# A change to a kernel

A Trainium2 kernel in raw Bass. Each change is traced through the code before it is run; then its result is given, and at the end why.

## The inputs

From the reference program:

~~~python
D_MODEL = 1024
BATCH = 1
SEQ = 256
DEPTH = 2
DEC_BATCH = 8
DEC_SEQ = 8
PAST_LEN = 1024
PAGE_SIZE = 128
N_EVEN = (DEPTH + 1) // 2
N_ODD = DEPTH // 2
D_A = D_MODEL // 2
DH_A = 64
H_A = D_A // DH_A
R_DECAY = 64
R_ICLR = 64
R_GATE = 128
A_PROJ = 3 * D_A + R_DECAY + R_ICLR + R_GATE
GN_EPS = 64e-5
D_B = D_MODEL // 2
H_B = 4
C_B = D_B // H_B
CHUNK = 128
D_C = D_MODEL // 2
H_C = 8
DH_C = D_C // H_C
CONV_W = 4
LRU_C = 8.0
D_D = D_MODEL // 2
H_D = 8
DH_D = D_D // H_D
DILATED = ((128, 1), (512, 4), (2048, 16))
WINDOW_MAX = 2048
ATT_BLOCK = 128
N_BUCKETS = 32
BUCKET_MAX_DIST = WINDOW_MAX
NEG_BIG = -1e30
N_GROUPS = 4
EXP_PER_GROUP = 4
N_EXPERTS = N_GROUPS * EXP_PER_GROUP
TOP_K_INNER = 2
D_EXPERT = 512
NORM_EPS = 1e-6
kernel_name = 'hybrid_rwkv7_gmlp_rglru_dilated_hmoe_step'
~~~

The reference program's inputs, by name, type and shape:

~~~text
x_prompt: float32 [1, 256, 1024]
x_sample: float32 [8, 8, 1024]
state_wkv: float32 [1, 8, 8, 64, 64]
state_shift: float32 [1, 8, 1792]
state_conv: float32 [1, 8, 3, 512]
state_rglru: float32 [1, 8, 512]
cache_k: float32 [1, 8, 1024, 8, 64]
cache_v: float32 [1, 8, 1024, 8, 64]
norm_mix: float32 [2, 1024]
norm_ffn: float32 [2, 1024]
norm_final: float32 [1024]
w_in_even: float32 [1, 1024, 2816]
w_out_even: float32 [1, 1024, 1024]
shift_mu: float32 [1, 1792]
decay_w0: float32 [1, 512]
decay_up: float32 [1, 64, 512]
iclr_a0: float32 [1, 512]
iclr_up: float32 [1, 64, 512]
gate_up: float32 [1, 128, 512]
key_k: float32 [1, 512]
key_a: float32 [1, 512]
bonus_r_k: float32 [1, 8, 64]
lnx_g: float32 [1, 512]
lnx_b: float32 [1, 512]
sgu_norm_g: float32 [1, 512]
sgu_norm_b: float32 [1, 512]
sgu_w: float32 [1, 4, 128, 128]
sgu_b: float32 [1, 4, 128]
w_in_odd: float32 [1, 1024, 2560]
w_out_odd: float32 [1, 1024, 1024]
conv_w: float32 [1, 4, 512]
conv_b: float32 [1, 512]
rgate_w: float32 [1, 8, 64, 64]
rgate_b: float32 [1, 512]
igate_w: float32 [1, 8, 64, 64]
igate_b: float32 [1, 512]
lru_lambda: float32 [1, 512]
rel_bias: float32 [32, 8]
router_group_w: float32 [2, 1024, 4]
router_group_b: float32 [2, 4]
router_expert_w: float32 [2, 1024, 16]
router_expert_b: float32 [2, 16]
exp_w_gate: float32 [2, 16, 1024, 512]
exp_w_up: float32 [2, 16, 1024, 512]
exp_w_down: float32 [2, 16, 512, 1024]
~~~

## The kernel

This version passes the check below. Parts that the changes do not touch are left out, as marked.

~~~python
from collections import namedtuple
from contextlib import ExitStack
import concourse.bass as bass
from concourse import mybir
F32 = mybir.dt.float32
F32R = mybir.dt.float32r
ALU = mybir.AluOpType
ACT = mybir.ActivationFunctionType
AX = mybir.AxisListType.X
P = 128
D = 1024
KT = D // P
# ... lines 13 to 18 left out
NE = 16
# ... lines 20 to 28 left out
MOE_CHUNKS = NE * EXPERT_CHUNKS
# ... lines 30 to 34 left out
AT_IN1 = AT_MOE0 + MOE_CHUNKS
AT_OUT1 = AT_IN1 + IN1_CHUNKS
AT_MOE1 = AT_OUT1 + OUT_CHUNKS
STREAM = AT_MOE1 + MOE_CHUNKS
# ... lines 39 to 50 left out
    at, out = 0, {}
# ... lines 52 to 83 left out
    return max(at for at in PHASES if at <= c)
# ... lines 85 to 101 left out
def decoder_layers(nc, ins, outs, stop=None):
    with ExitStack() as ctx:
# ... lines 104 to 106 left out
        def S(name):
            if name not in made:
                made[name] = ctx.enter_context(nc.semaphore(name))
            return made[name]
# ... lines 111 to 119 left out
        small = sb("small", [P, 380])
# ... lines 121 to 139 left out
        y_parts = overlay("y_parts", 20096, [P, 2, D], F32R)
# ... lines 141 to 163 left out
        lt = small[:, 0:60].rearrange("p (a b) -> p a b", a=3)
        ra = small[:, 60:120].rearrange("p (a b) -> p a b", a=3)
        rb = small[:, 120:180].rearrange("p (a b) -> p a b", a=3)
        rc = small[:, 180:240].rearrange("p (a b) -> p a b", a=3)
        rs = small[:, 288:324].rearrange("p (a b) -> p a b", a=12)
        eps_norm = small[:, 324:325]
        eps_gn = small[:, 325:326]
# ... lines 171 to 185 left out
        def heads_of(at, n=64, low=False):
            v = w_space[:, at:at + 8 * n] if low else arena[:, at:at + 8 * n]
            return v.rearrange("p (s t) -> p s t", s=8)
        def work_set(at, low=False):
# ... lines 190 to 204 left out
        w_end = small[:, 330:378].rearrange("p (a b) -> p a b", a=HT)
# ... lines 206 to 208 left out
        roots, rinv = small[:, 60:87], small[:, 87:114]
        gn_root, gn_rinv = small[:, 114:138], small[:, 138:162]
        mu_left, key_left, zero = small[:, 162:176], small[:, 176:180], small[:, 326:327]
        gates_rstd = state_flat[:, 192:243].rearrange("p (a b) -> p a b", a=3)
        gates_tok, rstd_tok = gates_rstd[:, :, 0:16], gates_rstd[:, :, 16:17]
        sums_sq = state_flat[:, 243:249].rearrange("p (h a) -> p h a", h=2)
        rms_base, rms_root = state_flat[:, 249:252], state_flat[:, 252:255]
# ... lines 216 to 250 left out
        def tile_product(eng, bank, slot, m, x_hi, x_lo, follow=False):
# ... lines 252 to 261 left out
        def norm_act(eng, i, split, ready=None, between=None):
# ... lines 263 to 271 left out
        def norm_root(eng, i):
            eng.wait_ge(S("norm_ms"), i + 1)
            eng.activation(s_root, ps[:, 2 if i == 2 else 0, 0:T], ACT.Sqrt, bias=eps_norm, scale=1.0 / D).then_inc(S("norm_root"), 1)
# ... lines 275 to 305 left out
        def dense_products(eng, at):
# ... lines 307 to 326 left out
            def down(c, e, it=None):
                eng.wait_ge(S("hid_lo_made"), e + 1 + (0 if it is None else it))
                for half in range(2):
                    chunk_ready(c + half, it)
                    for m in range(HT):
                        if half and (e + 1) % NE:
                            eng.wait_ge(S("down_added"), 2 * HT * e + m + 1 + (0 if it is None else 2 * HT * it))
                        elif half:
                            eng.wait_ge(S("final_added"), KT * (e // NE) + m + 1)
                        mm = half_product(eng, 4 + m, W_RING + (c - at + half) % 2, m, hid_hi, hid_lo, 0, True, True)
                        mm.then_inc(S("tile_done"), 1)
            return gate, up, down
# ... lines 339 to 379 left out
        def moe_pe(eng, layer, at, rest=lambda begun: None):
# ... lines 381 to 406 left out
        def dense_pe(eng, layer, at):
            ni, e0 = 1 + 2 * layer, NE * layer
            gate, up, down = dense_products(eng, at)
# ... lines 410 to 426 left out
            with eng.Fori(0, NE - 1) as it:
                gate(at + 4, e0 + 1, it)
                down(at + 6, e0, it)
                up(at + 8, e0 + 1, it)
            down(at + MOE_CHUNKS - 2, e0 + NE - 1)
            if layer:
                eng.wait_ge(S("final_added"), 2 * KT)
                for n in range(2):
                    for i in range(3):
                        turn_rows(eng, i, n, True).then_inc(S("rows_done"), 1)
            for name, n in (("turned_route", 4), ("gathered", 8), ("hid_turned", NE), ("moved", 32)):
                eng.sem_inc(S(name), n)
        def moe_act(eng, layer, at):
            first, second = HALF_BANKS[layer]
            if layer:
                tensor_did(eng, "s_out3")
                eng.activation(small[:, 327:328], eps_norm, ACT.Sqrt)
# ... lines 444 to 448 left out
            def squared(n):
                a, b = TOKEN_TILES[n % 3]
                eng.wait_ge(S("x_turned"), 6 * layer + n + 1)
                eng.activation(tok_lo[n // 3][0:b - a, n % 3, :], ps[0:b - a, first[n % 3], :], ACT.Square, accum_out=sums_sq[0:b - a, n // 3, n % 3:n % 3 + 1])\
                   .then_inc(S("squared"), 1)
# ... lines 454 to 457 left out
            for n in range(3):
                squared(n)
# ... lines 460 to 468 left out
            for n in range(3, 6):
                squared(n)
            eng.wait_ge(S("rms_base"), layer + 1)
            for i, (a, b) in enumerate(TOKEN_TILES):
                eng.wait_ge(S("squared"), 6 * layer + 4 + i)
                eng.activation(rms_root[0:b - a, i:i + 1], sums_sq[0:b - a, 1, i:i + 1], ACT.Sqrt, bias=rms_base[0:b - a, i:i + 1], scale=1.0 / D)\
# ... lines 475 to 487 left out
        def dense_split_hi(eng, at, c, it=None):
# ... lines 489 to 492 left out
        def dense_split_lo(eng, at, c, it=None):
# ... lines 494 to 533 left out
        def front_dve(eng, layer, at, i):
# ... lines 535 to 540 left out
            elif i == HT + 1:
                for n in range(3):
                    token_low(eng, layer, n)
                eng.wait_ge(S("squared"), 6 * layer + 3)
                eng.tensor_scalar(rms_base, sums_sq[:, 0, :], 1.0 / D, 1e-6, ALU.mult, ALU.add).then_inc(S("rms_base"), 1)
# ... lines 546 to 553 left out
        def moe_dve(eng, layer, at):
# ... lines 555 to 562 left out
            next_reads(eng, eng.reciprocal(rstd_tok, rms_root.unsqueeze(2)))
            raw_tok, bias = ps[:, second[0], 0:60].rearrange("p (a b) -> p a b", a=3), ps[:, second[0], 64:84]
            eng.tensor_tensor(lt[:, 0:2, :], raw_tok[:, 0:2, :], rstd_tok[:, 0:2, :].broadcast_to((P, 2, 20)), ALU.mult)
            next_reads(eng, eng.tensor_tensor(lt[0:64, 2, :], raw_tok[0:64, 2, :], rstd_tok[0:64, 2, :].broadcast_to((64, 20)), ALU.mult))
# ... lines 567 to 633 left out
        def dense_dve(eng, layer, at):
# ... lines 635 to 652 left out
            def add_down(e, it=None, c=None):
                done = "down_added" if it is not None else "final_added"
                for m in range(2 * HT):
                    more = 0 if it is None else 2 * HT * it
                    eng.wait_ge(S("tile_done"), tile(at + MOE_CHUNKS - 2 if it is None else at + 6, m) + (0 if it is None else EXPERT_TILES * it))
# ... lines 658 to 690 left out
        flag = small[:, 378:379].bitcast(mybir.dt.int32)
        tok_hi = overlay("tok_hi", 0, [P, 3, D], F32R)
# ... lines 693 to 710 left out
        LAST_DOWN = AT_MOE0 + MOE_CHUNKS - 1
# ... lines 712 to 719 left out
        final_w, y_rows = overlay("final_w", 0, [P, D], F32)[:, :], overlay("y_rows", D, [P, 3, D], F32)[:, :, :]
        def turn_rows(eng, i, n, stop=False):
            a, b = TOKEN_TILES[i]
            for k in range(HT):
                mm = eng.matmul(ps[0:b - a, FINAL_BANK[i][n], P * k:P * k + P], xt[:, HT * n + k, a:b], ident, start=(k == 0),
                                stop=(stop and k == HT - 1), skip_group_check=True)
            return mm
        def expert_chunk(at, e):
            return at + (EXPERT_CHUNKS * e - 2 if e else 0)
        def sorted_pe(eng, layer, at):
# ... lines 730 to 752 left out
            def down(c, e, between=None, halves=(0, 1), at_k={}):
                hh, hl = hid_parts(layer, e)
                eng.wait_ge(S("hid_lo_made"), e0 + e + 1)
                for n in halves:
                    if e % 4 == 0 and 4 * layer + e // 4:
                        eng.wait_ge(S("y_kept"), 2 * (4 * layer + e // 4 - 1) + n + 1)
                    if c + n == LAST_DOWN:
                        eng.wait_ge(S("last_parts"), 2)
                    else:
                        eng.wait_ge(S("w_lo_made"), c + n + 1)
                    hi, lo = (v(W_SLOT[c + n]).rearrange("p (k n) -> p k n", k=4) for v in (hi_slot, lo_slot))
                    out = ps[:, DOWN_BANK + n, :]
                    for k in range(HT):
                        if (n, k) in at_k:
                            at_k[n, k]()
                        if c + n == LAST_DOWN and k == 2:
                            eng.wait_ge(S("w_lo_made"), AT_IN1 + 1)
                        eng.matmul(out, hh[:, k, :], hi[:, k, :], start=(e % 4 == 0 and k == 0), stop=False)
                        eng.matmul(out, hh[:, k, :], lo[:, k, :], start=False, stop=False)
                        mm = eng.matmul(out, hl[:, k, :], hi[:, k, :], start=False, stop=(e % 4 == 3 and k == HT - 1))
                    mm.then_inc(S("tile_done"), 4)
                    if n == 0 and between is not None:
                        between()
            def gather():
                def part(k, i):
                    a, b = TOKEN_TILES[i]
                    cols = slice(P * k, P * k + P)
                    eng.matmul(ps[:, k, :], tok_hi[0:b - a, i, cols], select_r[0:b - a, i, :], start=(i == 0), stop=False)
                    mm = eng.matmul(ps[:, k, :], tok_lo[k // HT][0:b - a, i, P * (k % HT):P * (k % HT) + P], select_r[0:b - a, i, :], start=False, stop=(i == 2))
                    if i == 2:
                        mm.then_inc(S("gathered"), 1)
                eng.wait_ge(S("tok_low"), 6 * layer + 6)
                for i in range(3):
                    eng.wait_ge(S("select_made"), 3 * layer + i + 1)
                    for k in range(HT):
                        part(k, i)
                for k in range(HT, KT):
                    for i in range(3):
                        part(k, i)
            def scatter(q, ks):
                for k in ks:
                    eng.wait_ge(S("y_kept"), 2 * (4 * layer + q) + k // 4 + 1)
                    if k >= 3 and q == 3:
                        eng.wait_ge(S("final_added"), KT * layer + k - 2)
                    elif k >= 3:
                        eng.wait_ge(S("down_added"), 2 * HT * e0 + 32 * q + 4 * (k - 2))
                    out = ps[:, MOVE_BANK + k % 3, 0:T]
                    eng.matmul(out, y_hi[:, P * k:P * k + P], slot_rows[q], start=True, stop=False)
                    eng.matmul(out, y_lo[:, P * k:P * k + P], slot_rows[q], start=False, stop=True).then_inc(S("moved"), 1)
            def place_rows(g):
                bank = ROUTE_BANK[g]
                eng.wait_ge(S("x_lo_made"), KT * layer + bank + 1)
                eng.wait_ge(S("gates_tok"), layer + 1)
                for i, (a, b) in enumerate(TOKEN_TILES):
                    eng.transpose(ps[:, bank, a:b], select[0:b - a, i, g, :], ident[0:b - a, 0:b - a])
                for i, (a, b) in enumerate(TOKEN_TILES):
                    mm = eng.matmul(ps[:, bank, T:PG], select[0:b - a, i, g, :], gates_rstd[0:b - a, i, :], start=(i == 0), stop=(i == 2))
                mm.then_inc(S("turned_route"), 1)
            gather()
            place_rows(0)
            for e in range(NE):
                q, i = e // 4, e % 4
                c = expert_chunk(at, e)
                if e0 + e:
                    eng.wait_ge(S("silu_made"), HT * (e0 + e))
                product(c, q, GATE_BANK, (lambda: turn(e - 1)) if e else None)
                late = layer == 0 and e == NE - 1
                if e:
                    down(c + 2, e - 1, halves=(0,) if late else (0, 1))
                if e0 + e:
                    eng.wait_ge(S("hid_made"), e0 + e)
                if e == 0:
                    eng.wait_ge(S("route_kept"), 4 * layer + 1)
                product(c + (4 if e else 2), q, UP_BANK, (lambda: place_rows(e + 1)) if e < 3 else None)
                if q and i < 3:
                    scatter(q - 1, SCATTERED[i + 1])
            if layer == 0:
                down(at + MOE_CHUNKS - 6, NE - 2, halves=(1,), at_k={(1, 2): lambda: turn(NE - 1)})
                def scatter_first():
                    eng.wait_ge(S("down_added"), 2 * HT * e0 + 96)
                    scatter(3, range(3))
                down(at + MOE_CHUNKS - 2, NE - 1, at_k={(1, 3): scatter_first})
                scatter(3, range(3, 6))
                eng.wait_ge(S("w_lo_made"), AT_IN1 + 1)
                for k in range(KT):
                    first_tiles(eng, k)
                    if k < 2:
                        scatter(3, (6 + k,))
            else:
                eng.wait_ge(S("down_added"), 2 * HT * e0 + 96)
                for i, n in ((0, 0), (0, 1), (1, 0)):
                    turn_rows(eng, i, n)
# ... lines 845 to 858 stand in the diff
            e0 = NE * layer
            def hid_split(e):
                eng.wait_ge(S("hid_turned"), e0 + e + 1)
                eng.activation(hid_parts(layer, e)[0], ps[:, TURN_BANK, :].rearrange("p (k n) -> p k n", k=HT), ACT.Copy).then_inc(S("hid_hi_made"), 1)
            def y_keep(q, half):
                c = expert_chunk(at, 4 * q + 4) + 2 if q < 3 else at + MOE_CHUNKS - 2
                eng.wait_ge(S("tile_done"), tiles_through(c + half))
                if q and half == 0:
                    eng.wait_ge(S("moved"), 32 * layer + 8 * q)
                eng.activation(y_hi[:, 512 * half:512 * half + 512], ps[:, DOWN_BANK + half, :], ACT.Copy).then_inc(S("y_hi_kept"), 1)
            def gathered_hi(k):
                eng.wait_ge(S("gathered"), KT * layer + k + 1)
                eng.activation(x_hi[k], ps[:, k, :], ACT.Identity, bias=zero, scale=par(f"norm_ffn{layer}", k)).then_inc(S("x_hi_made"), 1)
            def route_kept(g):
                eng.wait_ge(S("turned_route"), 4 * layer + g + 1)
                eng.activation(slot_rows[g], ps[:, ROUTE_BANK[g], 0:T], ACT.Copy)
                eng.activation(slot_gates[:, g, :], ps[:, ROUTE_BANK[g], T:PG], ACT.Copy).then_inc(S("route_kept"), 1)
            split_hi(eng, at + 2)
            group_exp(eng, layer)
            for k in range(4):
                gathered_hi(k)
            pair_exp(eng, layer)
            for k in range(4, KT):
                gathered_hi(k)
            route_kept(0)
            split_hi(eng, at + 3)
            for e in range(NE):
                q, i = e // 4, e % 4
                c = expert_chunk(at, e)
                if e:
                    hid_split(e - 1)
                last = at + MOE_CHUNKS
                todo = [n for n in range(c + 4, c + (10 if e else 8)) if n < last]
                if layer == 0 and e == NE - 1:
                    todo[3] = AT_IN1
                for n in todo[0:1]:
                    split_hi(eng, n)
                eng.wait_ge(S("tile_done"), tiles_through(c + 1))
                if i == 0:
                    eng.wait_ge(S("route_kept"), 4 * layer + q + 1)
                eng.activation(h_tok_hid, ps[:, GATE_BANK, :], ACT.Silu, scale=slot_gates[:, q, NE:NE + 1]).then_inc(S("silu_made"), HT)
                for n in todo[1:3]:
                    split_hi(eng, n)
                if q and i == 0:
                    y_keep(q - 1, 0)
                    y_keep(q - 1, 1)
                for n in todo[3:4]:
                    split_hi(eng, n)
                for n in todo[4:]:
                    split_hi(eng, n)
                if e < 3:
# ... lines 910 to 916 stand in the diff
                hi, raw_ = hi_slot(W_SLOT[LAST_DOWN]), raw_chunk(LAST_DOWN)
                eng.wait_ge(S(f"raw_loaded{RAW_SLOT[LAST_DOWN]}"), 16 * RAW_LOADS[LAST_DOWN])
                eng.wait_ge(S("tile_done"), tiles_through(LAST_DOWN - 2))
                eng.activation(last_half(hi, 0), last_half(raw_, 0), ACT.Copy).then_inc(S("last_parts"), 1)
                eng.activation(last_half(hi, 1), last_half(raw_, 1), ACT.Copy).then_inc(S("w_hi_made"), 1)
                y_keep(3, 0)
                mix1_raw_hi(eng, 0)
                y_keep(3, 1)
                for k in range(1, KT):
                    mix1_raw_hi(eng, k)
            for name, n in (("norm_sq", 4), ("norm_root", 1), ("norm_hi", 2), ("gates_ch", 1), ("gate_rows", NE)):
                eng.sem_inc(S(name), n)
        def sorted_dve(eng, layer, at):
            e0 = NE * layer
            def hid_split(e):
                eng.wait_ge(S("hid_hi_made"), e0 + e + 1)
                hi, lo = hid_parts(layer, e)
                eng.tensor_tensor(lo, ps[:, TURN_BANK, :].rearrange("p (k n) -> p k n", k=HT), hi, ALU.subtract).then_inc(S("hid_lo_made"), 1)
            def add(q, ks):
                for k in ks:
                    eng.wait_ge(S("moved"), 32 * layer + 8 * q + k + 1)
                    mm = eng.tensor_tensor(xt[:, k, :], xt[:, k, :], ps[:, MOVE_BANK + k % 3, 0:T], ALU.add)
                    if q < 3:
                        mm.then_inc(S("down_added"), 4)
                    else:
                        mm.then_inc(S("final_added"), 1)
            def y_keep_lo(q, half):
                eng.wait_ge(S("y_hi_kept"), 2 * (4 * layer + q) + half + 1)
                cols = slice(512 * half, 512 * half + 512)
                eng.tensor_tensor(y_lo[:, cols], ps[:, DOWN_BANK + half, :], y_hi[:, cols], ALU.subtract).then_inc(S("y_kept"), 1)
            def gathered_lo(k):
                eng.wait_ge(S("x_hi_made"), KT * layer + k + 1)
                eng.scalar_tensor_tensor(x_lo[k], ps[:, k, :], par(f"norm_ffn{layer}", k), x_hi[k], ALU.mult, ALU.subtract).then_inc(S("x_lo_made"), 1)
            eng.sem_inc(S("gated"), NE)
            expert_choice(eng, layer)
            for k in range(4):
                gathered_lo(k)
            expert_gates(eng, layer)
            eng.tensor_tensor(gates_tok, gates_tok, rstd_tok.broadcast_to((P, 3, 16)), ALU.mult).then_inc(S("gates_tok"), 1)
            for k in range(4, KT):
                gathered_lo(k)
            split_lo(eng, at + 2)
            split_lo(eng, at + 3)
            for e in range(NE):
                q, i = e // 4, e % 4
                c = expert_chunk(at, e)
                if e:
                    hid_split(e - 1)
                if q:
                    add(q - 1, SCATTERED[i])
                last = at + MOE_CHUNKS
                todo = [n for n in range(c + 4, c + (10 if e else 8)) if n < last]
                if layer == 0 and e == NE - 1:
                    todo[3:4] = []
                ahead = 5 if e else 2
                for n in todo[0:ahead][0:3]:
                    split_lo(eng, n)
                if q and i == 0:
                    y_keep_lo(q - 1, 0)
                    y_keep_lo(q - 1, 1)
                for n in todo[3:ahead]:
                    split_lo(eng, n)
                if e == NE - 1 and layer == 0:
                    eng.wait_ge(S("w_hi_made"), AT_IN1)
                    eng.tensor_tensor(lo_slot(W_SLOT[AT_IN1]), raw_chunk(AT_IN1), hi_slot(W_SLOT[AT_IN1]), ALU.subtract).then_inc(S("w_lo_made"), 1)
                if i == 0:
                    eng.wait_ge(S("route_kept"), 4 * layer + q + 1)
                eng.wait_ge(S("silu_made"), HT * (e0 + e + 1))
                eng.wait_ge(S("tile_done"), tiles_through(c + (3 if e == 0 else 4 if layer == 0 and e == NE - 1 else 5)))
                eng.scalar_tensor_tensor(h_tok_hid, h_tok_hid, slot_gates[:, q, e:e + 1], ps[:, UP_BANK, :], ALU.mult, ALU.mult).then_inc(S("hid_made"), 1)
                for n in todo[ahead:]:
                    split_lo(eng, n)
            hid_split(NE - 1)
            if layer == 0:
                hi, lo, raw_ = hi_slot(W_SLOT[LAST_DOWN]), lo_slot(W_SLOT[LAST_DOWN]), raw_chunk(LAST_DOWN)
                eng.wait_ge(S("last_parts"), 1)
                eng.tensor_tensor(last_half(lo, 0), last_half(raw_, 0), last_half(hi, 0), ALU.subtract).then_inc(S("last_parts"), 1)
                eng.wait_ge(S("w_hi_made"), AT_IN1 + 1)
                eng.tensor_tensor(last_half(lo, 1), last_half(raw_, 1), last_half(hi, 1), ALU.subtract).then_inc(S("w_lo_made"), 1)
                y_keep_lo(3, 0)
                add(3, range(3))
                mix1_raw_lo(eng, 0)
                y_keep_lo(3, 1)
                for k in range(3, KT):
                    add(3, (k,))
                    mix1_raw_lo(eng, k - 2)
                for k in range(KT - 2, KT):
                    mix1_raw_lo(eng, k)
            else:
                y_keep_lo(3, 0)
                y_keep_lo(3, 1)
                eng.sem_inc(S("final_added"), KT)
            eng.sem_inc(S("down_added"), 32)
            for name, n in (("norm_rstd", 1), ("norm_h", KT), ("norm_lo", 2)):
                eng.sem_inc(S(name), n)
        sq_left = [overlay(f"sq_left{n}", 6144 - LOW + 512 * n, [P, 512], F32)[:, :] for n in range(6)]
        def final_rows(n):
            a, b = TOKEN_TILES[n % 3]
            return b - a, ps[0:b - a, FINAL_BANK[n % 3][n // 3], :], y_rows[0:b - a, n % 3, 512 * (n // 3):512 * (n // 3) + 512]
        def final_act(eng):
            def root(i):
                m = final_rows(i)[0]
                eng.wait_ge(S("rms_base"), 3)
# ... lines 1020 to 1051 stand in the diff
                if i % 2 == 0:
                    eng.wait_ge(S("w_lo_made"), c + 1)
                if i >= 8:
                    eng.wait_ge(S(f"{n}_taken"), i - 7)
                mm = tile_product(eng, i % 8, W_SLOT[c], i % 2, h_hi, h_lo)
                mm.then_inc(S("tile_done"), 1)
        def out_proj_act(eng, at, done=0):
            for c in range(done, OUT_CHUNKS):
                split_hi(eng, at + c)
        def out_proj_dve(eng, n, at, done=0):
            for c in range(done, 2):
                split_lo(eng, at + c)
            for i in range(KT):
                eng.wait_ge(S("tile_done"), tile(at, i))
                eng.tensor_tensor(xt[:, i, :], xt[:, i, :], ps[:, i, 0:T], ALU.add).then_inc(S(f"{n}_taken"), 1)
                if i in (1, 3):
                    split_lo(eng, at + 2 + i // 2)
                front_dve(eng, 1, AT_MOE1, i)
        R_T, K_T, V_T = xs[:, 0:4, :], xs[:, 4:8, :], xs[:, 8:12, :]
        flat = lambda v: v.rearrange("p a b -> p (a b)")
        def prompt_sample(v, lead=0):
            return v[:, 0:TP], v[:, TP:T].rearrange("p (b s) -> p b s", b=NB)
        IN0_BANK = [n % 4 for n in range(2 * IN0_CHUNKS)]
        MIXED = [sum(i < A_TILES for i in IN0_ORDER[:n + 1]) for n in range(2 * IN0_CHUNKS)]
        K_MIXED, R_MIXED, V_MIXED = 6, 10, 14
        SPANS = ((0, 0), (P, 0), (T - P, 64))
        def mix0_act(eng):
            eng.wait_ge(S("constants_set"), 2)
            for q in range(4):
                eng.wait_ge(S(f"x_loaded{q // 2}"), 16)
                eng.activation(squares(0)[:, 2 * q:2 * q + 2, :], xt[:, 2 * q:2 * q + 2, :], ACT.Square).then_inc(S("norm_sq"), 1)
            split_hi(eng, AT_IN0)
            norm_root(eng, 0)
            split_hi(eng, AT_IN0 + 1)
            norm_split_hi(eng, 0)
            eng.wait_ge(S("small_loaded"), 16 * 7)
            eng.wait_ge(S("mix0_vector"), MIX0_VECTOR["left_made"])
            def lora_in():
                eng.wait_ge(S("shift_mixed"), 1)
                eng.activation(xs[0:64, 12, :], xs[0:64, 12, :], ACT.Tanh).then_inc(S("lora_in"), 1)
            def gate_in():
                eng.wait_ge(S("shift_mixed"), 2)
                eng.activation(xs[:, 13, :], xs[:, 13, :], ACT.Sigmoid).then_inc(S("lora_in"), 1)
            def sgu_squares():
                eng.wait_ge(S("mix0_vector"), MIX0_VECTOR["sgu_centred"])
                eng.activation(sq_gv, gv, ACT.Square).then_inc(S("sgu_sq"), 1)
            def decay():
                for j in range(HT):
                    eng.wait_ge(S("lora_done"), j + 1)
                    eng.activation(s1[:, j, :], ps[:, 4 + j, 0:T], ACT.Sigmoid, bias=par("decay_w0", j)).then_inc(S("decay_sig"), 1)
            def iclr():
                for j in range(HT):
                    eng.wait_ge(S("lora_done"), HT + j + 1)
                    eng.activation(s4[:, j, :], ps[:, 4 + j, 0:T], ACT.Sigmoid, bias=par("iclr_a0", j)).then_inc(S("iclr_made"), 1)
            def key_squares():
                for j in range(HT):
                    eng.wait_ge(S("shift_mixed"), K_MIXED - HT + j + 1)
                    eng.activation(s6[:, j, :], K_T[:, j, :], ACT.Square, scale=par("key_k", j)).then_inc(S("kk_sq"), 1)
            def key_factor():
                eng.wait_ge(S("iclr_made"), HT)
                for j in range(HT):
                    eng.activation(s5[:, j, :], s4[:, j, :], ACT.Identity, bias=key_left[:, j:j + 1], scale=par("key_a", j)).then_inc(S("key_factor"), 1)
            def roots_made():
                eng.wait_ge(S("mix0_vector"), MIX0_VECTOR["roots_in"])
                eng.activation(roots, roots, ACT.Sqrt).then_inc(S("roots_made"), 1)
            def decays(i):
                eng.wait_ge(S("mix0_vector"), MIX0_VECTOR["log_prev"])
                to, src, scale = ((s3, s2, -0.6065306597126334), (s1, s1, -0.6065306597126334), (s2, s2, 0.6065306597126334))[i]
                eng.activation(to, src, ACT.Exp, scale=scale).then_inc(S("decays_made"), 1)
            def vn_shifted():
                eng.wait_ge(S("mix0_vector"), MIX0_VECTOR["vn_scaled"])
                for j in range(HT):
                    eng.activation(gv[:, j, :], gv[:, j, :], ACT.Identity, bias=par("sgu_b", j)).then_inc(S("vn_made"), 1)
            def vn_rows():
                for i in range(3):
                    eng.wait_ge(S("vn_turned"), i + 1)
                    n = P if i < 2 else TS
                    eng.activation(vn_tok[0:n, i, :], ps[0:n, 5 + i, :], ACT.Copy).then_inc(S("vn_tok_made"), 1)
            def bonus_kept():
                eng.wait_ge(S("mix0_vector"), MIX0_VECTOR["reads_made"])
# ... lines 1132 to 1173 left out
            eng.activation(gn_root, ps[:, 0, 0:24], ACT.Sqrt, bias=eps_gn, scale=1.0 / 64).then_inc(S("gn_root"), 1)
# ... lines 1175 to 1177 left out
        def mix0_dve(eng):
            eng.memset(small[:, 0:60], 0.0).then_inc(S("constants_set"), 1)
            eng.memset(zero, 0.0)
            eng.memset(eps_norm, 1e-6)
# ... lines 1182 to 1493 left out
        def wkv_pe(eng):
# ... lines 1495 to 1516 left out
            def turn_rows(bank, high, low):
                for j in range(HT):
                    eng.transpose(ps[:, bank, P * j:P * j + P], high[:, j, T - P:T], ident)
                for j in range(HT):
                    mm = eng.transpose(ps[0:TS, bank, P * j:P * j + P], low[:, j, TP:T], ident)
                mm.then_inc(S("wkv_product2"), 1)
# ... lines 1523 to 1672 left out
            turn_rows(7, V_T, V_T)
# ... lines 1674 to 1693 left out
            turn_rows(5, K_T, s4)
# ... lines 1695 to 1993 left out
        def mix1_act(eng):
            eng.activation(small[:, 327:328], eps_norm, ACT.Sqrt)
# ... lines 1996 to 2093 left out
            eng.activation(lru_m, lru_m, ACT.Sqrt, scale=0.25).then_inc(S("mix1_scalar"), 1)
# ... lines 2095 to 2543 left out
                out1_rows(eng, i, (0, 1, 2, 3), False, True).then_inc(S("tile_done"), 1)
            for i in range(HT, KT):
                out1_rows(eng, i, range(KT), True, True).then_inc(S("tile_done"), 1)
                front_pe(eng, 1, i)
        def out1_rows(eng, i, ks, start, stop):
            c = AT_OUT1 + i // 2
            if i == 2 and not stop:
                vector_did(eng, "out_lo")
            else:
                eng.wait_ge(S("w_lo_made"), c + 1)
            hi, lo = (v(W_SLOT[c]).rearrange("p (m k n) -> p m k n", m=2, k=KT) for v in (hi_slot, lo_slot))
            out = ps[:, i, 0:T]
            for k in ks:
                y_hi_, y_lo_ = (attn_hi[:, k - HT, :], attn_lo[:, k - HT, :]) if k >= HT else (h_hi[:, k, :], h_lo[:, k, :])
                eng.matmul(out, hi[:, i % 2, k, :], y_hi_, start=(start and k == ks[0]), stop=False)
                eng.matmul(out, hi[:, i % 2, k, :], y_lo_, start=False, stop=False)
                mm = eng.matmul(out, lo[:, i % 2, k, :], y_hi_, start=False, stop=(stop and k == ks[-1]))
            return mm
        def mix1_pool(eng):
            eng.wait_ge(S("bias_loaded"), 64)
            eng.wait_ge(S("norm_lo"), 6)
            for h in range(8):
                eng.tensor_tensor(bias_p[:, h, :], bias_p[:, h, :], count_p, ALU.add)
            eng.tensor_tensor(bias_s, bias_s, count_s, ALU.add).then_inc(S("biases_made"), 1)
        @block.sync
        def _(eng):
            for q in range(2):
                eng.dma_start(xt[:, 4 * q:4 * q + 4, :], ins["x"][:, 4 * q:4 * q + 4, :]).then_inc(S(f"x_loaded{q}"), 16)
            eng.dma_start(consts[:, 0:2 * P], ins["consts"][:, 0:2 * P]).then_inc(S("norm_loaded"), 16)
            eng.dma_start(params[:, :], ins["params"]).then_inc(S("norm_loaded"), 16)
            for c in range(2):
                load_chunk(eng, c)
            for to, name in ((router[:, :, :, :], "router"), (shift0, "shift0"), (lora, "lora"), (sw, "sgu_w"), (sw8, "sgu_w8")):
                eng.dma_start(to, ins[name]).then_inc(S("small_loaded"), 16)
            eng.dma_start(consts[:, 2 * P:NCONST], ins["consts"][:, 2 * P:NCONST]).then_inc(S("small_loaded"), 16)
            eng.dma_start(sbias, ins["sgu_bias"].broadcast_to((P, HT, T))).then_inc(S("small_loaded"), 16)
            for c in range(2, RAW_RING):
                load_chunk(eng, c)
            eng.dma_start(swkv, ins["wkv0"]).then_inc(S("wkv0_loaded"), 16)
            for c in range(RAW_RING, AT_MOE0 + RAW_RING):
                load_chunk(eng, c)
            eng.wait_ge(S("out0_taken"), 1)
            eng.wait_ge(S("states_stored"), 32)
            for c in range(AT_MOE0 + RAW_RING, AT_IN1 + RAW_RING):
                load_chunk(eng, c)
            eng.wait_ge(S("tile_done"), tiles_through(AT_IN1 - 1))
            eng.wait_ge(S("w_lo_made"), AT_IN1 + 1)
            for to, name in ((lru_w, "lru_gates"), (conv0, "conv0"), (lru0, "lru0")):
                eng.dma_start(to, ins[name]).then_inc(S("lru_loaded"), 16)
            for to, name in ((bias_p, "bias_prompt"), (bias_s, "bias_sample")):
                eng.dma_start(to, ins[name]).then_inc(S("bias_loaded"), 16)
            for n in KV_LOADS[0:4]:
                load_kv(eng, n)
            for to, name in ((count_p, "count_prompt"), (count_s, "count_sample")):
                eng.dma_start(to, ins[name]).then_inc(S("bias_loaded"), 16)
            load_chunk(eng, AT_IN1 + RAW_RING)
            for n in KV_LOADS[4:6]:
                load_kv(eng, n)
            for c in range(AT_IN1 + RAW_RING + 1, AT_IN1 + 9):
                load_chunk(eng, c)
            for n in KV_LOADS[6:10]:
                load_kv(eng, n)
            load_chunk(eng, AT_IN1 + 9)
            for n in KV_LOADS[10:14]:
                load_kv(eng, n)
            load_chunk(eng, AT_OUT1 + 2)
            for n in KV_LOADS[14:18]:
                load_kv(eng, n)
            load_chunk(eng, AT_OUT1)
            for n in KV_LOADS[18:26]:
                load_kv(eng, n)
            load_chunk(eng, AT_OUT1 + 1)
            for n in KV_LOADS[26:]:
                load_kv(eng, n)
            for c in range(AT_OUT1 + RAW_RING, AT_MOE1 + RAW_RING):
                load_chunk(eng, c)
            eng.wait_ge(S("out1_taken"), 1)
            for c in range(AT_MOE1 + RAW_RING, STREAM):
                load_chunk(eng, c)
            for name, n in (("gathered", 2 * KT), ("route_kept", 8), ("gated", 2 * NE)):
# ... lines 2624 to 2631 stand in the diff
        def _(eng):
            mix0_act(eng)
            out_proj_act(eng, AT_OUT0, 2)
            moe_act(eng, 0, AT_MOE0)
            mix1_act(eng)
            out_proj_act(eng, AT_OUT1, 2)
            moe_act(eng, 1, AT_MOE1)
            final_act(eng)
        @block.vector
        def _(eng):
            mix0_dve(eng)
            moe_dve(eng, 0, AT_MOE0)
            mix1_dve(eng)
            out_proj_dve(eng, "out1", AT_OUT1, 2)
            moe_dve(eng, 1, AT_MOE1)
            final_dve(eng)
        @block.tensor
        def _(eng):
            mix0_pe(eng)
            def second_layer(begun):
                mix1_pe(eng, begun)
                moe_pe(eng, 1, AT_MOE1)
            moe_pe(eng, 0, AT_MOE0, second_layer)
        @block.gpsimd
        def _(eng):
            eng.memset(hid_hi[:, 0, :].bitcast(F32), 1.0).then_inc(S("warm_set"), 1)
            eng.wait_ge(S("norm_loaded"), 32)
            eng.wait_ge(S("small_loaded"), 16 * 7)
            rows, at = router[:, :, :, :].rearrange("p l k n -> p (l k) n"), PCOL["norm_ffn0"][0]
            eng.tensor_tensor(rows, rows, params[:, at:at + 2 * KT].unsqueeze(2).broadcast_to((P, 2 * KT, 20)), ALU.mult).then_inc(S("router_scaled"), 1)
            eng.wait_ge(S("vn_made"), HT)
            eng.dma_start(outs["chunk_v"], gv[:, :, TP:T]).then_inc(S("chunk_v_stored"), 16)
            eng.wait_ge(S("in0_taken"), IN0_ORDER.index(A_TILES - 3) + 1)
            eng.dma_start(outs["shift"], shift_out).then_inc(S("shift_stored"), 16)
            eng.wait_ge(S("state_made"), 5)
            eng.dma_start(outs["wkv_p"], state[:, :, :]).then_inc(S("states_stored"), 16)
            eng.wait_ge(S("sample_state"), HT)
            eng.wait_ge(S("states_stored"), 16)
            eng.dma_start(outs["wkv_s"], swkv).then_inc(S("states_stored"), 16)
            mix1_pool(eng)
            eng.wait_ge(S("in1_taken"), V_DONE)
            eng.dma_start(outs["value"], v1).then_inc(S("value_stored"), 16)
            eng.dma_start(outs["key"], k1).then_inc(S("rows_stored"), 16)
            eng.wait_ge(S("mix1_vector"), MIX1_VECTOR["xc_made"])
            eng.dma_start(outs["conv"], conv_out).then_inc(S("rows_stored"), 16)
            eng.wait_ge(S("mix1_vector"), MIX1_VECTOR["lru_kept"])
            eng.dma_start(outs["lru"], lru_out).then_inc(S("rows_stored"), 16)
            eng.wait_ge(S("rows_stored"), 48)
            for name, n in (("value_stored", 16), ("chunk_v_stored", 16), ("shift_stored", 16), ("states_stored", 32)):
                eng.wait_ge(S(name), n)
def lay_consts():
    import numpy as np
    c = np.zeros((P, NCONST), np.float32)
    def put(name, a):
        at, n = CCOL[name]
        c[:a.shape[0], at:at + n] = a
    i, j = np.arange(64)[:, None], np.arange(64)[None, :]
    twice = lambda a: np.concatenate([a, a], 0).astype(np.float32)
    block = lambda n: (i // n) == (j // n)
    put("ident", np.eye(P))
    put("ones", np.ones((P, P)))
    put("head_ones", np.kron(np.eye(2), np.ones((64, 64))))
    t = np.arange(T)
    starts = np.where(t < TP, t % C == 0, (t - TP) % NS == 0)
    put("reset", np.broadcast_to(1.0 - starts, (P, T)))
    put("mask_prompt", twice(np.concatenate([i < j, i <= j], 1)))
    put("mask_sample", twice(np.concatenate([(i < j) & block(8), (i <= j) & block(8)], 1)))
    put("diag8", twice((i < j) & block(8)))
    put("low8", twice((i > j) & block(8)))
    put("low16", twice((i > j) & block(16) & ~block(8)))
    put("low32", twice((i > j) & block(32) & ~block(16)))
    put("low64", twice((i > j) & ~block(32)))
    put("eye64", twice(i == j))
    put("own_batch", twice(np.arange(TS)[:, None] // NS == np.arange(NB)[None]))
    ii, jj = np.arange(P)[:, None], np.arange(P)[None]
    put("tri", (ii <= jj).astype(np.float32))
    put("first", np.broadcast_to(np.concatenate([4.0 - np.arange(4), 16.0 - np.arange(16)]), (P, 20)))
    r = np.arange(P)
    same = ((r // 64)[:, None] == np.arange(16)[None] // 8) & ((r % 8)[:, None] == np.arange(16)[None] % 8)
    put("same_query", np.concatenate([same & ((r // 32) % 2 == jp)[:, None] for jp in range(2)], 1))
# ... lines 2712 to 2723 left out
def lay_out(inputs):
# ... lines 2725 to 2729 left out
    x = np.concatenate([g["x_prompt"].reshape(TP, D), g["x_sample"].reshape(TS, D)], 0)
# ... lines 2731 to 2736 left out
    place(AT_IN0, g["w_in_even"][0].reshape(D, 2 * IN0_CHUNKS, P)[:, list(IN0_ORDER)].reshape(D, -1), 2)
    place(AT_OUT0, g["w_out_even"][0], 2)
    place(AT_IN1, g["w_in_odd"][0].reshape(D, 2 * IN1_CHUNKS, P)[:, list(IN1_ORDER)].reshape(D, -1), 2)
    place(AT_OUT1, g["w_out_odd"][0], 2)
    for layer, at in enumerate((AT_MOE0, AT_MOE1)):
        for e in range(NE):
# ... lines 2743 to 2746 left out
            d = at + MOE_CHUNKS - 2 if e == NE - 1 else at + EXPERT_CHUNKS * (e + 1)
# ... lines 2748 to 2753 left out
        at, n = PCOL[name]
# ... lines 2755 to 2768 left out
    a["final_w"] = g["norm_final"].reshape(1, D)
# ... lines 2770 to 2804 left out
OUTS = {"y": (P, 3, D), "shift": (P, A_TILES, 9), "wkv_p": (P, HT, 64), "wkv_s": (P, HT, NB, 64), "chunk_v": (P, HT, TS),
        "conv": (P, HT, 27), "lru": (P, HT, 9), "key": (P, HT, T), "value": (P, HT, T)}
def gather(o):
    rows = lambda v: v.transpose(2, 1, 0).reshape(v.shape[2], -1)
    y = o["y"].transpose(1, 0, 2).reshape(3 * P, D)[:T]
# ... lines 2810 to 2814 left out
    return (y[None, :TP], y[TP:].reshape(NB, NS, D), wkv_p, shift[None, :1], conv[None, None, :3], lru[None, :1],
# ... lines 2816 to 2829 left out
~~~

## The check

Each version is built for the chip and then run in the instruction-level simulator with its race detector on. The run must end, and the outputs must be finite and agree with the reference within bounds. A version can fail by a data race, a semaphore race, a deadlock, NaN or inf, wrong values, a read of memory that it has not written, or a refusal by the build. The simulator fills memory that was never written with NaN and refuses most reads of bytes that still belong to an earlier tile.

## Change 1, to the kernel above

~~~diff
--- before.py
+++ after.py
@@ -845,14 +845,15 @@
                 turn(NE - 1)
                 for i, n in ((1, 1), (2, 0)):
                     turn_rows(eng, i, n)
-                down(at + MOE_CHUNKS - 2, NE - 1, lambda: turn_rows(eng, 2, 1))
-                for n in range(2):
+                def last_rows(n):
                     eng.wait_ge(S("y_kept"), 2 * (4 * layer + 3) + n + 1)
                     cols = slice(512 * n, 512 * n + 512)
                     for i, (a, b) in enumerate(TOKEN_TILES):
                         out = ps[0:b - a, FINAL_BANK[i][n], :]
                         eng.matmul(out, slot_rows[3][:, a:b], y_hi[:, cols], start=False, stop=False, skip_group_check=True)
                         eng.matmul(out, slot_rows[3][:, a:b], y_lo[:, cols], start=False, stop=True, skip_group_check=True).then_inc(S("rows_done"), 1)
+                down(at + MOE_CHUNKS - 2, NE - 1, lambda: turn_rows(eng, 2, 1), at_k={(1, 3): lambda: last_rows(0)})
+                last_rows(1)
             for name, n in (("norm_ms", 1), ("gates_back", 1), ("gate_bc", NE)):
                 eng.sem_inc(S(name), n)
         def sorted_act(eng, layer, at):
@@ -910,7 +911,6 @@
                     route_kept(e + 1)
             hid_split(NE - 1)
             if layer:
-                eng.activation(small[:, 327:328], eps_norm, ACT.Sqrt)
                 y_keep(3, 0)
                 y_keep(3, 1)
             else:
@@ -1020,32 +1020,43 @@
                 eng.wait_ge(S("squared"), 16 + i)
                 eng.activation(rms_root[0:m, i:i + 1], sums_sq[0:m, 1, i:i + 1], ACT.Sqrt, bias=rms_base[0:m, i:i + 1], scale=1.0 / D)\
                    .then_inc(S("rms_root"), 1)
+            eng.activation(small[:, 327:328], eps_norm, ACT.Sqrt)
             for n in range(6):
                 m, row, _ = final_rows(n)
                 eng.wait_ge(S("rows_done"), n + 1)
                 eng.activation(sq_left[n][0:m, :], row, ACT.Square, accum_out=sums_sq[0:m, n // 3, n % 3:n % 3 + 1]).then_inc(S("squared"), 1)
-            for i in range(3):
-                root(i)
-            for i in range(3):
+                if n > 2:
+                    root(n - 3)
+            for i in range(2):
                 m, _, out = final_rows(3 + i)
                 eng.wait_ge(S("final_weighted"), 4 + i)
                 eng.wait_ge(S("final_rstd"), i + 1)
                 eng.activation(out, out, ACT.Identity, bias=zero[0:m, :], scale=rstd_tok[0:m, i, :]).then_inc(S("y_second"), 1)
         def final_dve(eng):
             eng.wait_ge(S("final_w_loaded"), 16)
-            for n in range(6):
+            def weighted(n):
                 m, row, out = final_rows(n)
                 eng.wait_ge(S("squared"), 13 + n)
                 eng.tensor_tensor(out, row, final_w[0:m, 512 * (n // 3):512 * (n // 3) + 512], ALU.mult).then_inc(S("final_weighted"), 1)
-                if n == 2:
-                    eng.tensor_scalar(rms_base, sums_sq[:, 0, :], 1.0 / D, 1e-6, ALU.mult, ALU.add).then_inc(S("rms_base"), 1)
-            for i in range(3):
+            def scaled_first(i):
                 m, _, out = final_rows(i)
                 eng.wait_ge(S("rms_root"), 7 + i)
                 eng.reciprocal(rstd_tok[0:m, i, :], rms_root[0:m, i:i + 1]).then_inc(S("final_rstd"), 1)
                 eng.wait_ge(S("final_rstd"), i + 1)
                 eng.wait_ge(S("final_weighted"), i + 1)
                 eng.tensor_scalar(out, out, rstd_tok[0:m, i, :], None, ALU.mult).then_inc(S("y_scaled"), 1)
+            for n in range(3):
+                weighted(n)
+            eng.wait_ge(S("squared"), 15)
+            eng.tensor_scalar(rms_base, sums_sq[:, 0, :], 1.0 / D, 1e-6, ALU.mult, ALU.add).then_inc(S("rms_base"), 1)
+            weighted(3)
+            scaled_first(0)
+            weighted(4)
+            scaled_first(1)
+            scaled_first(2)
+            m, row, out = final_rows(5)
+            eng.wait_ge(S("squared"), 18)
+            eng.scalar_tensor_tensor(out, row, rstd_tok[0:m, 2, :], final_w[0:m, 512:1024], ALU.mult, ALU.mult).then_inc(S("y_scaled"), 1)
         def project_pe(eng, n, at, chunks):
             for i in range(2 * chunks):
                 c = at + i // 2
@@ -2624,8 +2635,9 @@
                 eng.wait_ge(S(name), n)
             eng.dma_start(final_w, ins["final_w"].broadcast_to((P, D))).then_inc(S("final_w_loaded"), 16)
             for i, (a, b) in enumerate(TOKEN_TILES):
-                eng.wait_ge(S("y_scaled"), i + 1)
-                eng.wait_ge(S("y_second"), i + 1)
+                eng.wait_ge(S("y_scaled"), i + 1 if i < 2 else 4)
+                if i < 2:
+                    eng.wait_ge(S("y_second"), i + 1)
                 eng.dma_start(outs["y"][0:b - a, i, :], y_rows[0:b - a, i, :]).then_inc(S("y_stored"), 16)
             eng.wait_ge(S("y_stored"), 48)
         @block.scalar
~~~

### Trace

1. The diff, hunk by hunk.
- `sorted_pe`, layer 1 tail: the loop over `n` becomes `last_rows(n)`. `last_rows(0)` is called inside the last `down`, at half 1, k = 3, and `last_rows(1)` after it. Touched: `y_kept`, `rows_done`, `slot_rows[3]`, `y_hi`, `y_lo`, banks `FINAL_BANK[i][n]`.
- `sorted_act`: the dummy Sqrt into `small[:, 327:328]` is removed.
- `final_act`: the dummy Sqrt is added, `root(n - 3)` follows each Square with n > 2, and the second-half scaling covers i = 0, 1 only.
- `final_dve`: split into `weighted` and `scaled_first`, interleaved. Row tile 2's second half is one `scalar_tensor_tensor` that increments `y_scaled`.
- `block.sync`: the store of tile 2 waits `y_scaled` ≥ 4 and not `y_second`.

2. Can PE block for ever at `last_rows(0)`? Its wait is `2 * (4 * layer + 3) + n + 1` = 15 on `y_kept`. Layer 0 gives 8 increments and layer 1's q = 0..2 give 6, so the count is 14 and number 15 is `y_keep_lo(3, 0)`. That needs `y_hi_kept` ≥ 15 from ACT's `y_keep(3, 0)`. `y_keep(3, 0)` waits `tiles_through(c)`, which half 0 reaches with `mm.then_inc(S("tile_done"), 4)` before half 1 begins. It also waits `moved` ≥ 32 + 24 = 56; layer 0 supplies 32 and layer 1's three scatters 8 each. None of this needs half 1. On DVE only `hid_split(NE - 1)` stands in front, and it had to finish before `down` passed `hid_lo_made`. The wait resolves.

3. Does ACT's `y_keep(3, 1)` form a cycle? It waits half 1's `tile_done`, which PE issues after `last_rows(0)`; that needs only `y_keep(3, 0)`, earlier on ACT. DVE's `y_keep_lo(3, 1)` is likewise after (3, 0). `last_rows(1)` waits 16, which both supply. No cycle.

4. Is the accumulation state right? `turn_rows` opens each bank with `start=(k == 0)`. (0,0), (0,1), (1,0), then (1,1), (2,0), stand before `down`. (2,1) is `between`, run after half 0. So all three `FINAL_BANK[i][0]` banks are seeded before `last_rows(0)`, and (2,1) before `last_rows(1)`. The added matmuls have `start=False`, so they clear nothing.

The values of `FINAL_BANK` and `DOWN_BANK` are left out. The new risk would be one of `FINAL_BANK[i][0]` equal to `DOWN_BANK + 1`. Those three banks are seeded before half 1, and half 1 of expert 15 continues a group begun at e = 12 (`start=(e % 4 == 0 and k == 0)`), so a seed there would already have cleared its bits in the passing kernel. `DOWN_BANK` holds the same group's half 0 until its evacuation, and the seeds of the n = 0 banks precede half 0 as well. The banks must be disjoint. The Trainium skill's PSUM page says a `start` clears bits only over its own bank and the quadrants written, so the open group in `DOWN_BANK + 1` keeps its partial sum across the interruption. Layer 0's `scatter_first` interrupts at the same (1, 3) with matmuls to other banks, so an open group there is accepted by the simulator.

5. What do the moved matmuls read? `slot_rows[3][:, a:b]`, and columns 0:512 of `y_hi` and `y_lo`. ACT's and DVE's (3, 1) writes go to columns 512:1024, so they do not overlap even if concurrent. `y_kept` = 15 covers the low write directly and the high write through `y_hi_kept`. `slot_rows[3]` was written by `route_kept(3)` during e = 2, before ACT's later `silu_made` signals that PE waited for.

6. Is `rows_done` now early enough to let ACT overwrite weights still in use? `last_rows(0)` raises it to 3 before half 1 ends, and `final_act` writes `sq_left[n]`, an overlay. On ACT, `y_keep(3, 1)` stands before `final_act` and waits half 1's `tile_done`, so the first Square still follows every `down` matmul. DVE's first write to `y_rows` waits `squared` ≥ 13 and follows too. This order is a real wait, not queue order.

7. `final_act`, run by hand. `squared` starts at 12.
- n = 0: waits `rows_done` 1, makes 13. n = 2 makes 15.
- n = 3: makes 16, then `root(0)` waits `rms_base` 3 and `squared` 16, making `rms_root` 7.
- n = 5: makes 18, then `root(2)` makes `rms_root` 9.

Could `root(0)` starve? DVE makes `rms_base` 3 after `weighted(0..2)` and `squared` 15, all met before n = 3. The Square's accumulator is read by the root only after the wait on its completion. `rms_base` reads `sums_sq[:, 0, :]` while ACT writes `sums_sq[:, 1, :]`, columns 243:246 against 246:249; disjoint.

8. `final_dve`, run by hand.
- `weighted(3)` waits 16 and makes `final_weighted` 4.
- `scaled_first(0)` waits `rms_root` 7, makes `final_rstd` 1, waits it, makes `y_scaled` 1.
- `weighted(4)` waits 17, which ACT reaches without needing anything later from DVE; `final_weighted` 5.
- `scaled_first(1)`, `(2)`: `rms_root` 8 and 9, `y_scaled` 2 and 3.
- The last op waits 18 and makes `y_scaled` 4.

ACT's loop waits `final_weighted` 4 and 5 with `final_rstd` 1 and 2, which match the halves it scales in place. No wait asks for `final_weighted` 6 or `y_second` 3 in the printed code.

9. Is the new `scalar_tensor_tensor` legal and ordered? Inputs: `row` in PSUM, `final_w[0:m, 512:1024]` in SBUF, scalar `rstd_tok[0:m, 2, :]`, a [64, 1] fp32. That is one PSUM tensor, as the PSUM page of the Trainium skill requires, and all start at partition 0. The scalar comes from the same engine, where the DRAIN after every DVE op does not make it visible; `eng.wait_ge(S("final_rstd"), i + 1)` with i = 2 closes that. `final_w` is covered by `final_w_loaded`. The result (row × rstd) × w equals the former product apart from rounding.

10. Bank conflicts at the tail: DVE reads bank n only after `squared` 13 + n, so ACT has left it; ACT is then on another n. PE's `last_rows(1)` writes the n = 1 banks, which ACT opens only from `rows_done` 4. The six banks are necessarily distinct, since all six hold live rows at once.

11. Stores: tile 0 at `y_scaled` 1 and `y_second` 1; tile 1 at 2 and 2; tile 2 at `y_scaled` 4, which covers both DVE writes. Each threshold counts increments from one engine in order.

12. The dummy Sqrt: column 327 has no printed reader and its printed writers are all ACT. `eps_norm` was set at the start. The removed line carried no wait. The dense path's `rows_done` order (n outer, i inner) fits `final_act` unchanged.

13. Weighing: no count is left unmet and no access unordered. The riskiest new access is `last_rows(0)` reading `y_hi` and `y_lo` in the middle of half 1, closed by `eng.wait_ge(S("y_kept"), 2 * (4 * layer + 3) + n + 1)`. The forecast is that the version passes.

Verdict before the run: it passes the check (chance of passing: 92 in 100).

### Result

The version passed the check. It also gave the right result on a Trainium2 chip.

## Why change 1 passed

A near version failed with a semaphore race:

~~~text
SemaphoreRace: DVE (I-4589) increments semaphore 130:y_second from 2 to 3 and is not ordered after SP (I-612)'s wait for it >= 1, which can be met by Activation (I-2328) (incremented it to 1) and also by this update: on hardware the wait may pass after either.
~~~

From that version to this one:

~~~diff
--- before.py
+++ after.py
@@ -1057,5 +1057,5 @@
             m, row, out = final_rows(5)
             eng.wait_ge(S("squared"), 18)
-            eng.scalar_tensor_tensor(out, row, rstd_tok[0:m, 2, :], final_w[0:m, 512:1024], ALU.mult, ALU.mult).then_inc(S("y_second"), 1)
+            eng.scalar_tensor_tensor(out, row, rstd_tok[0:m, 2, :], final_w[0:m, 512:1024], ALU.mult, ALU.mult).then_inc(S("y_scaled"), 1)
         def project_pe(eng, n, at, chunks):
             for i in range(2 * chunks):
@@ -2636,6 +2636,7 @@
             eng.dma_start(final_w, ins["final_w"].broadcast_to((P, D))).then_inc(S("final_w_loaded"), 16)
             for i, (a, b) in enumerate(TOKEN_TILES):
-                eng.wait_ge(S("y_scaled"), i + 1)
-                eng.wait_ge(S("y_second"), i + 1)
+                eng.wait_ge(S("y_scaled"), i + 1 if i < 2 else 4)
+                if i < 2:
+                    eng.wait_ge(S("y_second"), i + 1)
                 eng.dma_start(outs["y"][0:b - a, i, :], y_rows[0:b - a, i, :]).then_inc(S("y_stored"), 16)
             eng.wait_ge(S("y_stored"), 48)
~~~

The weakest place is the hand-over to the stores. The second half of tile 2 moves from ACT to DVE, while ACT still scales the second halves of tiles 0 and 1. The near version let that DVE op increment `y_second`, which ACT also increments. Nothing orders DVE's last op after ACT's two scalings: it waits `squared` ≥ 18, and `rstd_tok` for tile 2 needs `rms_root` 9, both of which ACT meets before its loop. SP's wait for `y_second` ≥ 1 could therefore be met by DVE, with tile 0's second half perhaps not yet scaled. The message names exactly this: DVE's increment, SP's wait for >= 1, and Activation's increment to 1.

In the passing version the op ends in `.then_inc(S("y_scaled"), 1)`, so `y_scaled` counts only DVE's four ops and `y_second` only ACT's two. SP waits `i + 1 if i < 2 else 4`, and 4 covers both DVE writes of tile 2. The rule comes from the message: a wait must not be reachable by another increment that is ordered neither after the wait nor after the increments that the wait counted.

The early `last_rows(0)` holds too. Its `y_kept` wait for 15 needs nothing from half 1, and the three `FINAL_BANK[i][0]` banks are seeded before `down`.

The trace in hindsight. Step 11 decided it: "Each threshold counts increments from one engine in order." That is the property the near version lacked. The counts recompute: `y_kept` 8 + 6 + 1 = 15, `moved` 32 + 24 = 56, `squared` 12 + 6 = 18, `y_scaled` 3 + 1 = 4. Step 4 inferred that the banks are disjoint without the values of `FINAL_BANK` and `DOWN_BANK`. Steps 2 and 3 rest on the left-out `tiles_through`, and step 9 on the left-out dtype behind `rstd_tok`. The simulator run settles these doubts for this kernel, and the chip run gave the right result as well.

To carry over. When part of a job moves to another engine, check that its increment goes to a semaphore whose earlier waits cannot be met by it out of turn, and recount each waiter's threshold against the engine that now increments.
